# A change to a kernel

A Trainium2 kernel in Tile for eight cores. Each change is traced through the code before it is run; then its result is given, and at the end why.

## The inputs

From the reference program:

~~~python
D_MODEL = 1024
BATCH = 1
SEQ = 256
DEPTH = 2
CHUNK = 64
D_MIX = D_MODEL
POOL_WINDOWS = (2, 4, 8, 16)
N_POOL_GROUPS = len(POOL_WINDOWS)
D_POOL = D_MIX // 4
POOL_GC = D_POOL // N_POOL_GROUPS
D_SGU = D_MIX // 2
SGU_HEADS = 4
SGU_HD = D_SGU // SGU_HEADS
SGU_BLOCK = 128
D_CONV = D_MIX - D_POOL - D_SGU
CONV_W = 3
D_IN = D_POOL + 2 * D_SGU + 3 * D_CONV
SPLITS = (D_POOL, D_POOL + D_SGU, D_POOL + 2 * D_SGU, D_POOL + 2 * D_SGU + D_CONV, D_POOL + 2 * D_SGU + 2 * D_CONV)
D_FF = (7 * D_MODEL) // 2
N_EXPERTS = 8
TOP_K = 2
N_DENSE = (DEPTH + 1) // 2
N_MOE = DEPTH // 2
EPS = 1e-6
kernel_name = "hybrid_pool_sgu_shortconv_moe"
_drawn_inputs = setup_float32
def setup_float32(seed: int = 0) -> dict:
    key = jax.random.key(0)
    ks = jax.random.split(key, 24)
    def nrm(k, shape, scale):
        return jax.random.normal(k, shape, jnp.float32) * scale
    return {
        "x": nrm(ks[0], (BATCH, SEQ, D_MODEL), 1.0),
        "norm1_g": 1.0 + nrm(ks[1], (DEPTH, D_MODEL), 0.05),
        "w_in": nrm(ks[2], (DEPTH, D_MODEL, D_IN), D_MODEL ** -0.5),
        "pool_w": nrm(ks[3], (DEPTH, N_POOL_GROUPS, POOL_GC, POOL_GC), POOL_GC ** -0.5),
        "pool_scale": 1.0 + nrm(ks[4], (DEPTH, D_POOL), 0.1),
        "sgu_ln_g": 1.0 + nrm(ks[5], (DEPTH, D_SGU), 0.05),
        "sgu_ln_b": nrm(ks[6], (DEPTH, D_SGU), 0.02),
        "sgu_w": nrm(ks[7], (DEPTH, SGU_HEADS, SGU_BLOCK, SGU_BLOCK), SGU_BLOCK ** -0.5),
        "sgu_b": 1.0 + nrm(ks[8], (DEPTH, SGU_HEADS, SGU_BLOCK), 0.05),
        "conv_w": nrm(ks[9], (DEPTH, CONV_W, D_CONV), CONV_W ** -0.5),
        "group_g": 1.0 + nrm(ks[10], (DEPTH, D_MIX), 0.05),
        "w_out": nrm(ks[11], (DEPTH, D_MIX, D_MODEL), D_MIX ** -0.5),
        "norm2_g": 1.0 + nrm(ks[12], (DEPTH, D_MODEL), 0.05),
        "ffn_w_gate": nrm(ks[13], (N_DENSE, D_MODEL, D_FF), D_MODEL ** -0.5),
        "ffn_w_up": nrm(ks[14], (N_DENSE, D_MODEL, D_FF), D_MODEL ** -0.5),
        "ffn_w_down": nrm(ks[15], (N_DENSE, D_FF, D_MODEL), D_FF ** -0.5),
        "router_w": nrm(ks[16], (N_MOE, D_MODEL, N_EXPERTS), D_MODEL ** -0.5),
        "router_b": nrm(ks[17], (N_MOE, N_EXPERTS), 0.01),
        "moe_w_gate": nrm(ks[18], (N_MOE, N_EXPERTS, D_MODEL, D_FF), D_MODEL ** -0.5),
        "moe_w_up": nrm(ks[19], (N_MOE, N_EXPERTS, D_MODEL, D_FF), D_MODEL ** -0.5),
        "moe_w_down": nrm(ks[20], (N_MOE, N_EXPERTS, D_FF, D_MODEL), D_FF ** -0.5),
        "final_g": 1.0 + nrm(ks[21], (D_MODEL,), 0.05),
    }
def setup_float32(seed=0):
    import zlib
    import numpy as np
    out = dict(_drawn_inputs(seed))
    spreads = {}
    factors = {'sgu_ln_b': 3.386, 'router_b': 4.577}
    for name, (base, spread) in spreads.items():
        noise = np.random.default_rng([zlib.crc32(name.encode()), seed]).standard_normal(out[name].shape)
        drawn = base * np.exp(spread * noise) if base else spread * noise
        out[name] = __import__('jax').numpy.asarray(drawn.astype(out[name].dtype))
    for name, factor in factors.items():
        out[name] = (out[name] * factor).astype(out[name].dtype)
    return out
def setup_inputs():
    return {k: jnp.asarray(v).astype(jnp.bfloat16) for k, v in setup_float32(0).items()}
~~~

## The kernel

This version passes the check below. Parts that the changes do not touch are left out, as marked.

~~~python
import contextlib
import numpy as np
import ml_dtypes
import concourse.bass as bass
from concourse import mybir
G = [list(range(8))]
BF = mybir.dt.bfloat16
F32 = mybir.dt.float32
U32 = mybir.dt.uint32
AF = mybir.ActivationFunctionType
OP = mybir.AluOpType
EPS = 1e-6
CAP = 88
DEPTH = 3
DEEP = 6
FINE = 6
OVERFLOW = True
C8 = ("core_a", "core_b", "hbm")
C4 = ("core_a", "core_b")
def input_shard_spec():
    return {
        "pool_w": (None, C4, None, "hbm"),
        "pool_scale": (None, C8),
        "sgu_ln_g": (None, C8),
        "sgu_ln_b": (None, C8),
        "sgu_w": (None, C4, None, None),
        "sgu_b": (None, C4, None),
        "conv_w": (None, None, C8),
        "w_out": (None, None, C8),
        "norm2_g": (None, C8),
        "final_g": (C8,),
        "ffn_w_gate": (None, None, C8),
        "ffn_w_up": (None, None, C8),
        "ffn_w_down": (None, C8, None),
        "router_w": (None, C8, None),
        "moe_w_gate": (None, C8, None, None),
        "moe_w_up": (None, C8, None, None),
        "moe_w_down": (None, C8, None, None),
    }
def _tables():
    bf = ml_dtypes.bfloat16
    ident = np.eye(128, dtype=np.float32)
    ustrict = np.triu(np.ones((128, 128), np.float32), 1)
    ones = np.ones((128, 128), np.float32)
    ind3 = np.zeros((128, 4), np.float32)
    ind3[0:64, 0] = 1
# ... lines 47 to 56 left out
    iota = np.tile(np.arange(CAP, dtype=np.float32)[None], (128, 1))
    cb = np.concatenate([ident, ustrict, ones, ind3, ind24, ind8, iota], axis=1).astype(bf)
    band = np.zeros((8, 256, 256), np.float32)
    for c in range(8):
        w = 2 ** (c // 2 + 1)
        for i in range(256):
            lo = max(0, i - w + 1)
            band[c, lo:i + 1, i] = 1.0 / (i + 1 - lo)
            band[c, i, i] -= 1.0
# ... lines 66 to 69 left out
def kernel(tc, ins, outs):
# ... lines 71 to 76 left out
    NCH = 7
    FC = 512
    NCB = 644 + CAP
    NR = (256 + CAP - 1) // CAP - 1
    state = {"bulk": [], "depth": DEPTH}
    def bulk(o, s):
        d = nc.sync.dma_start(out=o, in_=s)
        if len(state["bulk"]) >= state["depth"]:
            tc.add_manual_dep(d.ins, state["bulk"][-state["depth"]].ins.name,
                              mybir.DependencyInfo(mybir.DependencyClass.Sync, mybir.DependencyReason.DATA),
                              reason="pace")
        state["bulk"].append(d)
    with contextlib.ExitStack() as es:
        P = es.enter_context(tc.sbuf_pool(name="persist", bufs=1))
        PS = es.enter_context(tc.psum_pool(name="pps", bufs=1))
        cnt = [0]
        def ps(shape, dt=F32, tag="ps"):
            cnt[0] += 1
            return PS.tile(shape, dt, name=f"ps{cnt[0]}", tag=tag, bufs=4)
        def pt_(shape, dt, name):
            return P.tile(shape, dt, name=name)
# ... lines 98 to 102 left out
        wd = [pt_([128, 4, 1024], BF, f"wd{i}") for i in range(6)]
        def load_chunk(i, gu=True, dn=True, fine=False):
            st = 1 if fine else 2
            for (t, src) in ((wg[i], "moe_w_gate"), (wu[i], "moe_w_up")) if gu else ():
                v = ins[src][0, 0].rearrange("(k p) f -> p k f", p=128)
                for k in range(0, 8, st):
                    bulk(t[:, k:k + st, :], v[:, k:k + st, i * FC:(i + 1) * FC])
            if not dn:
                return
            v = ins["moe_w_down"][0, 0].rearrange("(k p) f -> p k f", p=128)
            for k in range(4):
                for c in range(0, 1024, 512 * st):
                    bulk(wd[i][:, k, c:c + 512 * st], v[:, i * 4 + k, c:c + 512 * st])
        def carve(t, off, shape):
            n = int(np.prod(shape[1:]))
            v = t[:].rearrange("p a b -> p (a b)")[0:shape[0], off:off + n]
            if len(shape) == 3:
                v = v.rearrange("p (a b) -> p a b", a=shape[1])
            return v
        cb = pt_([128, 128], BF, "cb")
        cx = pt_([128, NCB - 128], BF, "cx")
        ident, ustrict, ones, ind3 = cb[:, 0:128], cx[:, 0:128], cx[:, 128:256], cx[:, 256:259]
        fi = pt_([128, 256 + CAP], F32, "fi")
        ind24, ind8, iota = fi[:, 0:128], fi[:, 128:256], fi[:, 256:256 + CAP]
        identf = pt_([128, 128], F32, "identf")
        bandt = pt_([128, 514], BF, "bandt")
        band = bandt[:, 0:512].rearrange("p (t i) -> p t i", t=2)
        pidt = pt_([128, 1], F32, "pidt")
        fgb = pt_([128, 128], BF, "fgb")
        rbb = pt_([128, 8], BF, "rbb")
        rw = pt_([128, 8], BF, "rw")
# ... lines 134 to 136 left out
        bufA = pt_([128, 8, 256], BF, "bufA")
        bufB = pt_([128, 8, 260], BF, "bufB")
        yrv = pt_([CAP, 8, 128], BF, "yrv")
        po = pt_([128, 8, 2, 128], BF, "po")
        lgr = pt_([128, 8, 2, 9], F32, "lgr")
        x3p = pt_([128, 256], F32, "x3p")
        R4 = "p r (t f) -> p r t f"
        yag = [bufA[:], bufA[:]]
        far = bufA[:]
        mo_recv = bufA[:].rearrange(R4, t=2)
        ob = bufA[:].rearrange("p r f -> p (r f)").rearrange("p (t d) -> p t d", t=2)
        xag = [bufB[:, :, 0:256], bufB[:, :, 0:256]]
        htok = bufB[:, :, 0:256].rearrange(R4, t=2)
        fin = bufB[:, :, 0:256].rearrange(R4, t=2)
        finss = bufB[:, :, 256:260].bitcast(F32)
        fs = po[:].rearrange("p r t f -> p r (t f)")
        pre = tc.sbuf_pool(name="pre", bufs=1)
        S = pre.__enter__()
        def sb(shape, dt, name, tag=None):
            return S.tile(shape, dt, name=name, tag=tag or name)
        W = [carve(wg[4], 0, [128, 8, 320]), carve(wd[4], 0, [128, 8, 320])]
# ... lines 158 to 165 left out
        def load_win(l):
            w = ins["w_in"][l].rearrange("(k p) c -> p k c", p=128)
            nc.sync.dma_start(out=W[l][:, :, 160:224], in_=w[:, :, bass.ds(pid * 64 + 768, 64)])
            nc.sync.dma_start(out=W[l][:, :, 224:288], in_=w[:, :, bass.ds((pid // 2) * 64, 64)])
            nc.sync.dma_start(out=W[l][:, :, 96:128], in_=w[:, :, bass.ds(pid * 32 + 1536, 32)])
            nc.sync.dma_start(out=W[l][:, :, 128:160], in_=w[:, :, bass.ds(pid * 32 + 1792, 32)])
            nc.sync.dma_start(out=W[l][:, :, 64:96], in_=w[:, :, bass.ds(pid * 32 + 1280, 32)])
            nc.sync.dma_start(out=W[l][:, :, 0:64], in_=w[:, :, bass.ds(pid * 64 + 256, 64)])
        def load_wo(l):
            w = ins["w_out"][l]
            nc.sync.dma_start(out=wo[l][0:64, :, :], in_=w[256:768, :].rearrange("(r p) c -> p r c", p=64))
            nc.sync.dma_start(out=wo[l][64:96, :, :], in_=w[0:256, :].rearrange("(r p) c -> p r c", p=32))
            nc.sync.dma_start(out=wo[l][96:128, :, :], in_=w[768:1024, :].rearrange("(r p) c -> p r c", p=32))
        sguw = sb([128, 2, 128], BF, "sguw")
        lnb = sb([128, 2, 64], BF, "lnb")
# ... lines 181 to 185 left out
        nc.scalar.dma_start(out=cb[:], in_=cb_d[:, 0:128])
        nc.sync.dma_start(out=xt[:, 0, :], in_=xv[:, 0, :])
        nc.scalar.dma_start(out=xt[:, 1, :], in_=xv[:, 1, :])
        load_win(0)
        nc.sync.dma_start(out=cx[:], in_=cb_d[:, 128:NCB])
        nc.sync.dma_start(out=bandt[:], in_=bp_d[bass.ds(pid, 1), :, :].rearrange("o p i -> p (o i)"))
        nc.gpsimd.dma_start(out=rows[13:15, 64:96], in_=ins["pool_scale"][:, :])
        nc.gpsimd.dma_start(out=rows[15:21, 64:96], in_=ins["conv_w"][:, :, :].rearrange("l w c -> (l w) c"))
# ... lines 194 to 199 left out
        gg_ = ins["group_g"]
        nc.sync.dma_start(out=rows[8:10, 0:64], in_=gg_[:, bass.ds(pid * 64 + 256, 64)])
        nc.sync.dma_start(out=rows[8:10, 64:128].rearrange("l (a c) -> l a c", a=2), in_=gg_[:, :].rearrange("l (a c) -> l a c", a=4)[:, 0:4:3, bass.ds(pid * 32, 32)])
        nc.sync.dma_start(out=rows[12:13, :], in_=ins["norm1_g"][1:2, bass.ds(pid * 128, 128)])
        load_wo(0)
        vg = ins["ffn_w_gate"][0].rearrange("(k p) f -> p k f", p=128)
# ... lines 206 to 214 left out
        load_wo(1)
        nc.gpsimd.dma_start(out=fgb[:], in_=ins["final_g"][:].partition_broadcast(128))
        nc.gpsimd.dma_start(out=rbb[:], in_=ins["router_b"][0].partition_broadcast(128))
        nc.gpsimd.dma_start(out=rw[:], in_=ins["router_w"][0])
        state["depth"] = FINE
        for i in range(4):
            load_chunk(i, fine=True)
        vst = [sb([128, 8, 2, 6], F32, f"vst{l}") for l in range(2)]
        yss = [sb([24, 256], F32, f"yss{l}") for l in range(2)]
        xss = [sb([8, 256], F32, f"xss{i}") for i in range(2)]
        nc.vector.memset(icol[:], 1.0 / 1024)
        nc.vector.memset(epst[:], EPS)
        es.callback(lambda: coll.__exit__(None, None, None))
        shared = [t[:] for t in vst + yss + xss + [bufA, bufB, yrv, lgr]]
        coll = tc.collective(replica_groups=G, shared_outs=shared, sems=16)
        cc = coll.__enter__()
        semi = iter(cc.sems)
        def bcast(dst, src, pat, kind="repeat"):
            s = next(semi)
            inc = cc.remote_dma_broadcast_einops(dst, src, remote_sem=s, **{kind: pat})
            cc.wait_inc(s, inc, acquire=[dst])
        def dep(a, b):
            tc.add_manual_dep(a.ins, b.ins.name, mybir.DependencyInfo(mybir.DependencyClass.NoSync, mybir.DependencyReason.SCHED_ONLY), reason="table order")
        def in_order(mark):
            last = {}
            for i in nc.cur_bb.bb.instructions[mark:]:
                if i.engine not in (mybir.EngineType.PE, mybir.EngineType.DVE, mybir.EngineType.Activation):
                    continue
                if i.engine in last:
                    tc.add_manual_dep(i, last[i.engine].name, mybir.DependencyInfo(mybir.DependencyClass.NoSync, mybir.DependencyReason.SCHED_ONLY), reason="program order")
                last[i.engine] = i
        tab = {"use": [], "ld": None}
        def A(*a, **k):
            i = nc.scalar.activation(*a, **k)
            if tab["ld"] is not None:
                dep(i, tab["ld"])
            tab["use"].append(i)
            return i
        def table(name):
            ld = nc.scalar.preload_act_table_set(name)
            for u in tab["use"]:
                dep(ld, u)
            tab["use"] = []
            tab["ld"] = ld
        RSQ = "abs_reciprocal_sqrt_and_small"
        SILU = "silu_and_others"
        table(RSQ)
        def rsqrt(dst, src):
            return A(dst, src, AF.Abs_reciprocal_sqrt, bias=epst[0:src.shape[0], 0:1])
        def scratch():
            cnt[0] += 1
            return ps([128, 256], tag="pd")
        kw = [None]
        def keepwarm(n, src, lhs=None):
            for _ in range(n):
                m = nc.tensor.matmul(kw[0][:, 0:src.shape[-1]], cb[0:src.shape[0], 0:128] if lhs is None else lhs, src, start=True, stop=True)
            return m
        wz = sb([128, 256], BF, "wz", tag="t3")
        nc.vector.memset(wz[:], 0.0)
        kw[0] = scratch()
        mark = len(nc.cur_bb.bb.instructions)
        keepwarm(12, wz[:], wz[:, 0:128])
        ss0 = sb([128, 2], F32, "ss0")
        r0 = sb([128, 2], F32, "r0")
        junk = po[:].rearrange("p r t f -> p (r t f)")[:, 0:1024]
        ptg = ps([128, 8], BF)
        nc.tensor.transpose(ptg[:], rowsg[:], ident[0:8, 0:8])
        cols1 = sb([128, 8], F32, "cols1")
        nc.vector.tensor_copy(cols1[:], ptg[:])
        cols = sb([128, 40], F32, "cols")
        gs = [cols[:, 10:11], cols[:, 11:12], cols[:, 12:13]]
        nc.gpsimd.tensor_copy(fi[:], cx[:, 260:260 + 256 + CAP])
        nc.gpsimd.tensor_copy(identf[:], ident)
        nc.gpsimd.tensor_copy(pidt[:], bandt[:, 512:513])
        dg = sb([128, 2, 128], F32, "dg", tag="t1")
# ... lines 290 to 296 left out
        def square(t):
            nc.scalar.activation(junk, xt[:, t, :], AF.Square, scale=1.0 / 32, accum_out=ss0[:, t:t + 1])
        def feed(k):
            pt = ps([128, 2, 128], BF)
            for t in range(2):
                nc.tensor.transpose(pt[:, t, :], xt[:, t, k * 128:(k + 1) * 128], ident)
            if k == 0:
                square(0)
            if k in (0, 2, 4, 5, 7):
                nc.vector.tensor_scalar(out=xT0[:, k, :], in0=pt[:].rearrange("p t f -> p (t f)"), scalar1=cols1[:, k:k + 1], scalar2=None, op0=OP.mult)
            else:
                nc.scalar.activation(xT0[:, k, :], pt[:].rearrange("p t f -> p (t f)"), AF.Copy, scale=cols1[:, k:k + 1])
            if k == 7:
                square(1)
                rsqrt(r0[:], ss0[:])
        def norm0():
            for t in range(2):
                nc.vector.tensor_scalar(out=dg[:, t, :], in0=ident, scalar1=r0[:, t:t + 1], scalar2=None, op0=OP.mult)
            nc.vector.tensor_tensor(out=ms0[:], in0=r0[:], in1=r0[:], op=OP.mult)
            return r0, ms0, rb0
        def between0():
            pb0 = ps([128, 256])
            for t in range(2):
                nc.tensor.matmul(pb0[:, t * 128:(t + 1) * 128], onesf[:], dg[:, t, :], start=True, stop=True)
            nc.vector.tensor_copy(rb0[:], pb0[:])
            ptr = ps([128, 40], BF)
            nc.tensor.transpose(ptr[:], rows[:], ident[0:40, 0:40])
            nc.vector.tensor_copy(cols[:], ptr[:])
            nc.gpsimd.tensor_tensor(out=dgw[64:96, :, :], in0=ident[64:96, 64:96].unsqueeze(1).broadcast_to([32, 6, 32]), in1=cols[64:96, 15:21].unsqueeze(2).broadcast_to([32, 6, 32]), op=OP.mult)
        WT = []
        def prep(l):
            pt = ps([128, 128], BF)
            nc.tensor.transpose(pt[:], sguw[:, l, :], ident)
            wt = sb([128, 128], BF, f"wt{l}")
            nc.vector.memset(wt[64:128, 0:64], 0.0)
            nc.scalar.copy(wt[0:64, :], pt[0:64, :])
            nc.scalar.copy(wt[64:128, 64:128], pt[64:128, 64:128])
            WT.append(wt)
# ... lines 335 to 337 left out
            def av(k):
                for t in range(2):
                    nc.tensor.matmul(pav[t], xT[:, k, t * 128:(t + 1) * 128], W[l][:, k, 160:288], start=(k == 0 and t == 0), stop=(k == 7 and t == 1))
# ... lines 341 to 363 left out
            def xc_():
                nc.vector.tensor_tensor(out=xc[96:128, :], in0=pT2[96:128, :], in1=rbc[96:128, :], op=OP.mult)
# ... lines 366 to 418 left out
            yT = sb([128, 256], BF, f"yT{l}", tag="yT")
# ... lines 420 to 439 left out
        def gather_x(i, xn, gcol):
# ... lines 441 to 453 left out
            def norm():
# ... lines 455 to 463 left out
                pb = ps([128, 256])
                pb_i = nc.tensor.matmul(pb[:], ind8[0:8, :], xss[i][:], start=True, stop=True)
                if i == 1:
                    dep(pb_i, pm_i)
                rb = sb([128, 256], F32, f"rb{i}", tag="rb")
                rsqrt(rb[:], pb[:])
                return rt, mt, rb
            return norm, xs
        x1 = mixer(0, xT0, norm0, xres, feed, between0)
        state["depth"] = DEEP
        load_chunk(4, dn=False)
        norm1, x1s = gather_x(0, x1, gs[0])
        act = sb([128, 4, 256], BF, "act")
        pdn = [ps([128, 2, 256], tag="pd") for m in range(4)]
        def ffn_down(f):
            n = 128 if f < 3 else 64
            for m in range(8):
                nc.tensor.matmul(pdn[m // 2][:, m % 2, :], fd[0:n, f, m * 128:(m + 1) * 128], act[0:n, f, :], start=(f == 0 and m % 2 == 0), stop=(f == 3 and m % 2 == 1))
        for f in range(4):
            n = 128 if f < 3 else 64
            pg = ps([128, 256])
            for k in range(8):
                lhs = ffw[:, k, f * 128:f * 128 + 128]
                nc.tensor.matmul(pg[:], lhs, xag[0][:, k, :], start=(k == 0), stop=(k == 7))
            if f == 0:
                _, _, rb1 = norm1()
                table(SILU)
            if f < 3:
                pu = ps([128, 256])
                for k in range(8):
                    nc.tensor.matmul(pu[:], ffw[:, k, 512 + f * 128:640 + f * 128], xag[0][:, k, :], start=(k == 0), stop=(k == 7))
                u_in, r_in = pu[:], rb1[:]
            else:
                u_in, r_in = pg[64:128, :], rb1[64:128, :]
            tg = sb([128, 256], F32, f"tg{f}", tag=f"t{1 + f % 2}")
# ... lines 499 to 506 left out
        for m in range(4):
            if m % 2 == 0:
                nc.vector.tensor_copy(fs[:, 2 * m:2 * m + 2, :], pdn[m][:])
            else:
                nc.scalar.copy(fs[:, 2 * m:2 * m + 2, :], pdn[m][:])
        bcast(far, fs, "R p S f -> S p R f", kind="rearrange")
        load_chunk(5)
        table(RSQ)
        kw[0] = scratch()
        keepwarm(8, fs[:, 7, :])
        prep(1)
        psum_r = ps([128, 256])
        nc.tensor.matmul(psum_r[:], identf[:], x1s[:], start=True, stop=False)
        for r in range(8):
            nc.tensor.matmul(psum_r[:], ident, far[:, r, :], start=False, stop=(r == 7))
        norm2, x2s = gather_x(1, psum_r, gs[2])
        x3 = mixer(1, xag[1], norm2, x2s)
        load_chunk(4, gu=False)
        xb = sb([128, 256], BF, "xb3", tag="xb")
        nc.vector.tensor_scalar(out=xb[:], in0=x3[:], scalar1=gs[1], scalar2=None, op0=OP.mult)
        sq = sb([128, 256], BF, "sq3", tag="sq")
        nc.scalar.activation(sq[:], x3[:], AF.Square)
        pl = ps([128, 2, 9])
        pt = ps([128, 2, 128], BF)
        for t in range(2):
            nc.tensor.matmul(pl[:, t, 0:8], xb[:, t * 128:(t + 1) * 128], rw[:], start=True, stop=True)
        for t in range(2):
            nc.tensor.matmul(pl[:, t, 8:9], sq[:, t * 128:(t + 1) * 128], icol[:], start=True, stop=True)
        for t in range(2):
            nc.tensor.transpose(pt[:, t, :], xb[:, t * 128:(t + 1) * 128], ident)
        ls = sb([128, 2, 9], F32, "ls")
        nc.vector.tensor_copy(ls[:], pl[:])
        bcast(lgr[:], ls[:], "R p t f -> S p R t f")
        hs = sb([128, 2, 128], BF, "hs")
        nc.scalar.copy(hs[:], pt[:])
        bcast(htok, hs[:], "R p t f -> S p R t f")
        nc.scalar.copy(x3p[:], x3[:])
        kw[0] = scratch()
        keepwarm(16, xb[:])
        in_order(mark)
        def pf(shape, name, dt=F32):
            return pt_(shape, dt, name)
        lsum = pf([128, 2, 9], "lsum")
        nc.vector.tensor_reduce(out=lsum[:], in_=lgr[:].rearrange("p r t f -> p t f r"), axis=mybir.AxisListType.X, op=OP.add)
        rt = pf([128, 2], "rt")
        rsqrt(rt[:], lsum[:, :, 8])
        table(SILU)
        lg = pf([128, 2, 8], "lg")
        m8 = pf([128, 2, 8], "m8")
        mi = pf([128, 2, 8], "mi", U32)
        for t in range(2):
            nc.vector.scalar_tensor_tensor(out=lg[:, t, :], in0=lsum[:, t, 0:8], scalar=rt[:, t:t + 1], in1=rbb[:], op0=OP.mult, op1=OP.add)
            nc.vector.max(out=m8[:, t, :], in_=lg[:, t, :])
            nc.vector.max_index(out=mi[:, t, :], in_max=m8[:, t, :], in_values=lg[:, t, :])
        sel = pf([128, 2, 2], "sel")
        nc.vector.tensor_scalar(out=sel[:], in0=mi[:, :, 0:2], scalar1=pidt[:], scalar2=None, op0=OP.is_equal)
        mkb = pf([128, 2], "mkb", BF)
        nc.vector.tensor_tensor(out=mkb[:], in0=sel[:, :, 0], in1=sel[:, :, 1], op=OP.add)
        ppos = ps([128, 3])
        nc.tensor.matmul(ppos[:, 0:1], ustrict, mkb[:, 0:1], start=True, stop=True)
        nc.tensor.matmul(ppos[:, 1:2], ones, mkb[:, 0:1], start=True, stop=False)
        nc.tensor.matmul(ppos[:, 1:2], ustrict, mkb[:, 1:2], start=False, stop=True)
        nc.tensor.matmul(ppos[:, 2:3], ones, mkb[:, 0:1], start=True, stop=False)
        nc.tensor.matmul(ppos[:, 2:3], ones, mkb[:, 1:2], start=False, stop=True)
        mr = pf([128, 2], "mr")
        nc.vector.tensor_tensor(out=mr[:], in0=mkb[:], in1=rt[:], op=OP.mult)
        pos = pf([128, 3], "pos")
        pos_i = nc.vector.tensor_copy(pos[:], ppos[:])
        gate = pf([128, 2, 2], "gate")
        wt_ = pf([128, 2], "wt_")
        cnti = pf([128, 1], "cnti", mybir.dt.int32)
        dep(nc.vector.tensor_copy(cnti[:], pos[:, 2:3]), pos_i)
        def gates(after):
            for j in range(2):
                dep(nc.vector.tensor_tensor(out=gate[:, :, j], in0=m8[:, :, j], in1=m8[:, :, 1 - j], op=OP.subtract), after)
            A(gate[:], gate[:], AF.Tanh, scale=0.5)
            nc.vector.tensor_scalar(out=gate[:], in0=gate[:], scalar1=0.5, scalar2=0.5, op0=OP.mult, op1=OP.add)
            wown = pf([128, 2, 2], "wown")
            nc.vector.tensor_tensor(out=wown[:], in0=gate[:], in1=sel[:], op=OP.mult)
            nc.vector.tensor_tensor(out=wt_[:], in0=wown[:, :, 0], in1=wown[:, :, 1], op=OP.add)
        def all_experts():
            mif = pf([128, 2, 2], "mif")
            nc.vector.tensor_copy(mif[:], mi[:, :, 0:2])
            oh = pf([128, 2, 2, 8], "oh")
            ohw = pf([128, 2, 2, 8], "ohw")
            for j in range(2):
                for t in range(2):
                    nc.vector.tensor_scalar(out=oh[:, j, t, :], in0=iota[:, 0:8], scalar1=mif[:, t, j:j + 1], scalar2=None, op0=OP.is_equal)
                    nc.vector.tensor_scalar(out=ohw[:, j, t, :], in0=oh[:, j, t, :], scalar1=gate[:, t, j:j + 1], scalar2=None, op0=OP.mult)
            mk8 = pf([128, 2, 8], "mk8", BF)
            nc.vector.tensor_tensor(out=mk8[:], in0=oh[:, 0], in1=oh[:, 1], op=OP.add)
            nc.vector.tensor_tensor(out=wt8[:], in0=ohw[:, 0], in1=ohw[:, 1], op=OP.add)
            return mk8
        def positions(mk8):
            pp8 = ps([128, 2, 8])
            nc.tensor.matmul(pp8[:, 0, :], ustrict, mk8[:, 0, :], start=True, stop=True)
            nc.tensor.matmul(pp8[:, 1, :], ones, mk8[:, 0, :], start=True, stop=False)
            nc.tensor.matmul(pp8[:, 1, :], ustrict, mk8[:, 1, :], start=False, stop=True)
            nc.vector.tensor_copy(pos8[:], pp8[:])
        pos8 = pf([128, 2, 8], "pos8")
        wt8 = pf([128, 2, 8], "wt8")
        nc.gpsimd.memset(po[:], 0.0)
        pre.__exit__(None, None, None)
        L = es.enter_context(tc.sbuf_pool(name="late", bufs=1, reuse_waits="tile"))
        wg.append(L.tile([128, 8, FC], BF, name="wg6"))
        wu.append(L.tile([128, 8, FC], BF, name="wu6"))
        wd.append(L.tile([128, 4, 1024], BF, name="wd6"))
        load_chunk(6)
        M = L
        last_sg = [None]
        sw8T = M.tile([CAP, 8, 2, 128], BF, name="sw8T")
        def select(tag, after=None):
            ssel = M.tile([128, 2, CAP], BF, name="ssel" + tag, tag="ssel", bufs=1)
            for t in range(2):
                ss_i = nc.vector.tensor_scalar(out=ssel[:, t, :], in0=iota, scalar1=pos[:, t:t + 1], scalar2=mr[:, t:t + 1], op0=OP.is_equal, op1=OP.mult)
            hsel = M.tile([128, 8, CAP], BF, name="hsel" + tag, bufs=1)
            for q in range(2):
                pgt = ps([128, 4, CAP])
                for kk in range(4):
                    for t in range(2):
                        nc.tensor.matmul(pgt[:, kk, :], htok[:, q * 4 + kk, t, :], ssel[:, t, :], start=(t == 0), stop=(t == 1))
                if q == 0:
                    nc.vector.tensor_copy(hsel[:, 0:4, :], pgt[:])
                else:
                    nc.scalar.copy(hsel[:, 4:8, :], pgt[:])
            if after is not None:
                after(ss_i)
            return hsel
        def hidden(i, hsel):
            pg = ps([128, 4, CAP])
            pu = ps([128, 4, CAP])
            for f in range(4):
                for k in range(8):
                    nc.tensor.matmul(pg[:, f, :], wg[i][:, k, f * 128:(f + 1) * 128], hsel[:, k, :], start=(k == 0), stop=(k == 7))
            for f in range(4):
                for k in range(8):
                    nc.tensor.matmul(pu[:, f, :], wu[i][:, k, f * 128:(f + 1) * 128], hsel[:, k, :], start=(k == 0), stop=(k == 7))
            sg = M.tile([128, 4, CAP], BF, name="sg", bufs=2)
            last_sg[0] = A(sg[:], pg[:], AF.Silu)
            a = M.tile([128, 4, CAP], BF, name="a", bufs=2)
            for hh in range(2):
                nc.vector.tensor_tensor(out=a[:, hh * 2:hh * 2 + 2, :], in0=sg[:, hh * 2:hh * 2 + 2, :], in1=pu[:, hh * 2:hh * 2 + 2, :], op=OP.mult)
            return a
        def down(i, a, py, first, last):
            for f in range(4):
                for m in range(8):
                    nc.tensor.matmul(py[m // 4][:, m % 4, :], wd[i][:, f, m * 128:(m + 1) * 128], a[:, f, :],
                                     start=(first and f == 0 and m % 4 == 0), stop=(last and f == 3 and m % 4 == 3))
        def y_copy(tag, py):
            yT_ = M.tile([128, 8, CAP], BF, name="yT" + tag, bufs=1)
            nc.vector.tensor_copy(yT_[:, 0:4, :], py[0][:])
            nc.scalar.copy(yT_[:, 4:8, :], py[1][:])
            return yT_
        def swt_of(e):
            swt = M.tile([128, 2, CAP], BF, name="swt", bufs=2)
            for t in range(2):
                nc.vector.tensor_scalar(out=swt[:, t, :], in0=iota, scalar1=pos8[:, t, e:e + 1], scalar2=wt8[:, t, e:e + 1], op0=OP.is_equal, op1=OP.mult)
            return swt
        def combine_weights(e, swt):
            pst = ps([CAP, 2, 128], BF)
            for t in range(2):
                nc.tensor.transpose(pst[:, t, :], swt[:, t, :], ident)
            nc.scalar.copy(sw8T[:, e], pst[:])
        hsel = select("", gates)
        def overflow_round():
            nc.vector.tensor_scalar(out=pos[:, 0:2], in0=pos[:, 0:2], scalar1=-float(CAP), scalar2=None, op0=OP.add)
            hso = select("o")
            swt = M.tile([128, 2, CAP], BF, name="swto", tag="swt", bufs=2)
            for t in range(2):
                nc.vector.tensor_scalar(out=swt[:, t, :], in0=iota, scalar1=pos[:, t:t + 1], scalar2=wt_[:, t:t + 1], op0=OP.is_equal, op1=OP.mult)
            pst = ps([CAP, 2, 128], BF)
            for t in range(2):
                nc.tensor.transpose(pst[:, t, :], swt[:, t, :], ident)
            swT = M.tile([CAP, 2, 128], BF, name="swT", bufs=1)
            nc.vector.tensor_copy(swT[:], pst[:])
            pyo = [ps([128, 4, CAP], tag="pd") for h in range(2)]
            for i in range(NCH):
                down(i, hidden(i, hso), pyo, i == 0, i == NCH - 1)
            yTo = y_copy("o", pyo)
            ybo = M.tile([CAP, 1024], BF, name="ybo", tag="yb", bufs=1)
            for h in range(2):
                pyt = ps([CAP, 512], BF)
                for m in range(4):
                    nc.tensor.transpose(pyt[:, m * 128:(m + 1) * 128], yTo[:, h * 4 + m, :], ident)
                nc.scalar.copy(ybo[:, h * 512:(h + 1) * 512], pyt[:])
            for h in range(2):
                for t in range(2):
                    pc = ps([128, 4, 128])
                    nc.tensor.matmul(pc[:].rearrange("p a b -> p (a b)"), swT[:, t, :], ybo[:, h * 512:(h + 1) * 512], start=True, stop=True)
                    dst = po[:, h * 4:(h + 1) * 4, t, :]
                    nc.vector.tensor_tensor(out=dst, in0=dst, in1=pc[:], op=OP.add)
        count = nc.values_load(cnti[0:1, 0:1], min_val=0, max_val=256)
        mark = len(nc.cur_bb.bb.instructions)
        py = None
        acts = {}
        for i in range(NCH - 1):
            if i == 0:
                mk8 = all_experts()
            sw = [swt_of(e) for e in (2 * i - 2, 2 * i - 1)] if 1 <= i <= 4 else []
            acts[i] = hidden(i, hsel)
            if i == 0:
                positions(mk8)
                py = [ps([128, 4, CAP], tag="pd") for h in range(2)]
            else:
                down(i - 1, acts[i - 1], py, i == 1, False)
            for j, w in enumerate(sw):
                combine_weights(2 * i - 2 + j, w)
        down(NCH - 2, acts[NCH - 2], py, False, True)
        yT_ = y_copy("", py)
        L6 = NCH - 1
        a6 = hidden(L6, hsel)
        py2 = [ps([CAP, 512], tag="pd") for h in range(2)]
        for h in range(2):
            for m in range(4):
                nc.tensor.matmul(py2[h][:, m * 128:(m + 1) * 128], yT_[:, h * 4 + m, :], ident, start=(m == 0), stop=False)
        for f in range(4):
            for h in range(2):
                nc.tensor.matmul(py2[h][:], a6[:, f, :], wd[L6][:, f, h * 512:(h + 1) * 512], start=False, stop=(f == 3))
        yb = M.tile([CAP, 1024], BF, name="yb", bufs=1)
        nc.vector.tensor_copy(yb[:, 0:512], py2[0][:])
        nc.scalar.copy(yb[:, 512:1024], py2[1][:])
        in_order(mark)
        if OVERFLOW:
            kf = ps([128, 256 + CAP])
            for _ in range(5):
                nc.tensor.matmul(kf[:], identf[:], fi[:], start=True, stop=True)
            with tc.If(count > CAP):
                with tc.For_i(0, NR):
                    overflow_round()
        mark = len(nc.cur_bb.bb.instructions)
        bcast(yrv[:], yb[:].rearrange("p (S f) -> p S f", S=8), "R p S f -> S p R f", kind="rearrange")
        bcast(mo_recv, po[:], "R p S t f -> S p R t f", kind="rearrange")
        tab["use"], tab["ld"] = [], None
        table(RSQ)
        px4 = [ps([128, 128]) for t in range(2)]
        for t in range(2):
            nc.tensor.matmul(px4[t][:], x3p[:, t * 128:(t + 1) * 128], identf[:], start=True, stop=False)
        for t in range(2):
            for e in range(8):
                nc.tensor.matmul(px4[t][:], sw8T[:, e, t, :], yrv[:, e, :], start=False, stop=False)
        for t in range(2):
            for r in range(8):
                nc.tensor.matmul(px4[t][:], ident, mo_recv[:, r, t, :], start=False, stop=(r == 7))
        x4g = M.tile([128, 260], BF, name="x4g")
        j4 = M.tile([128, 2, 128], F32, name="j4")
        for t in range(2):
            nc.vector.tensor_tensor(out=x4g[:, t * 128:(t + 1) * 128], in0=px4[t][:], in1=fgb[:], op=OP.mult)
            nc.scalar.activation(j4[:, t, :], px4[t][:], AF.Square, scale=1.0 / 32, accum_out=x4g[:, 256 + 2 * t:258 + 2 * t].bitcast(F32))
        bcast(bufB[:].bitcast(U32), x4g[:].bitcast(U32), "R p f -> S p R f")
        fs_ = M.tile([128, 2], F32, name="fs_")
        nc.vector.tensor_reduce(out=fs_[:], in_=finss.rearrange("p r t -> p t r"), axis=mybir.AxisListType.X, op=OP.add)
        rsqrt(fs_[:], fs_[:])
        in_order(mark)
        obv = [ob[:, t, :].rearrange("p (r f) -> p r f", r=8) for t in range(2)]
        nc.vector.tensor_scalar(out=obv[0], in0=fin[:, :, 0, :], scalar1=fs_[:, 0:1], scalar2=None, op0=OP.mult)
        nc.scalar.activation(obv[1][:, 0:5, :], fin[:, 0:5, 1, :], AF.Copy, scale=fs_[:, 1:2])
        nc.vector.tensor_scalar(out=obv[1][:, 5:8, :], in0=fin[:, 5:8, 1, :], scalar1=fs_[:, 1:2], scalar2=None, op0=OP.mult)
        for t in range(2):
            (nc.sync if t == 0 else nc.scalar).dma_start(out=out[0, t * 128:(t + 1) * 128, :], in_=ob[:, t, :])
~~~

## The check

Each version is built for the chip and then run in the instruction-level simulator with its race detector on. The run must end, and the outputs must be finite and agree with the reference within bounds. A version can fail by a data race, a semaphore race, a deadlock, NaN or inf, wrong values, a read of memory that it has not written, or a refusal by the build. The simulator fills memory that was never written with NaN and refuses most reads of bytes that still belong to an earlier tile. Tile gives a tile its slot at its first write; tiles of one tag take their slots in the order in which the code first writes them, while other ready work may be reordered; a deadlock over slots is found when the kernel is built. The race detector takes semaphore waits and drains, with what follows from them, as order. Queue order serves between TensorE's matmuls and transposes, except in the row-tile case below; on another engine it does not order a compute instruction's write after an earlier compute instruction's read, whatever the distance. It also counts as data races, when nothing orders them, two engines on one PSUM bank and 32-partition quadrant, reads included; two matmuls from different row tiles of one tiling mode into one bank and quadrant; and two Pool instructions in which different Q7 cores both read or both write the same 16 partitions, the cores being counted from each operand's start partition. A wait on an engine's compute instruction covers its earlier compute instructions. Most reads of SBUF or PSUM bytes last written under another tensor's name are refused, padding included.

## Change 1, to the kernel above

~~~diff
--- before.py
+++ after.py
@@ -14,7 +14,6 @@
 DEPTH = 3
 DEEP = 6
 FINE = 6
-OVERFLOW = True
 C8 = ("core_a", "core_b", "hbm")
 C4 = ("core_a", "core_b")
 def input_shard_spec():
@@ -229,8 +228,8 @@
         coll = tc.collective(replica_groups=G, shared_outs=shared, sems=16)
         cc = coll.__enter__()
         semi = iter(cc.sems)
-        def bcast(dst, src, pat, kind="repeat"):
-            s = next(semi)
+        def bcast(dst, src, pat, kind="repeat", sem=None):
+            s = sem if sem is not None else next(semi)
             inc = cc.remote_dma_broadcast_einops(dst, src, remote_sem=s, **{kind: pat})
             cc.wait_inc(s, inc, acquire=[dst])
         def dep(a, b):
@@ -562,20 +561,17 @@
         nc.vector.tensor_scalar(out=sel[:], in0=mi[:, :, 0:2], scalar1=pidt[:], scalar2=None, op0=OP.is_equal)
         mkb = pf([128, 2], "mkb", BF)
         nc.vector.tensor_tensor(out=mkb[:], in0=sel[:, :, 0], in1=sel[:, :, 1], op=OP.add)
-        ppos = ps([128, 3])
+        ppos = ps([128, 2])
         nc.tensor.matmul(ppos[:, 0:1], ustrict, mkb[:, 0:1], start=True, stop=True)
         nc.tensor.matmul(ppos[:, 1:2], ones, mkb[:, 0:1], start=True, stop=False)
         nc.tensor.matmul(ppos[:, 1:2], ustrict, mkb[:, 1:2], start=False, stop=True)
-        nc.tensor.matmul(ppos[:, 2:3], ones, mkb[:, 0:1], start=True, stop=False)
-        nc.tensor.matmul(ppos[:, 2:3], ones, mkb[:, 1:2], start=False, stop=True)
         mr = pf([128, 2], "mr")
         nc.vector.tensor_tensor(out=mr[:], in0=mkb[:], in1=rt[:], op=OP.mult)
-        pos = pf([128, 3], "pos")
+        pos = pf([128, 2], "pos")
         pos_i = nc.vector.tensor_copy(pos[:], ppos[:])
         gate = pf([128, 2, 2], "gate")
         wt_ = pf([128, 2], "wt_")
         cnti = pf([128, 1], "cnti", mybir.dt.int32)
-        dep(nc.vector.tensor_copy(cnti[:], pos[:, 2:3]), pos_i)
         def gates(after):
             for j in range(2):
                 dep(nc.vector.tensor_tensor(out=gate[:, :, j], in0=m8[:, :, j], in1=m8[:, :, 1 - j], op=OP.subtract), after)
@@ -598,11 +594,16 @@
             nc.vector.tensor_tensor(out=wt8[:], in0=ohw[:, 0], in1=ohw[:, 1], op=OP.add)
             return mk8
         def positions(mk8):
-            pp8 = ps([128, 2, 8])
+            pp8 = ps([128, 3, 8])
             nc.tensor.matmul(pp8[:, 0, :], ustrict, mk8[:, 0, :], start=True, stop=True)
             nc.tensor.matmul(pp8[:, 1, :], ones, mk8[:, 0, :], start=True, stop=False)
             nc.tensor.matmul(pp8[:, 1, :], ustrict, mk8[:, 1, :], start=False, stop=True)
-            nc.vector.tensor_copy(pos8[:], pp8[:])
+            for t in range(2):
+                nc.tensor.matmul(pp8[:, 2, :], ones, mk8[:, t, :], start=(t == 0), stop=(t == 1))
+            nc.vector.tensor_copy(pos8[:], pp8[:, 0:2, :])
+            mx = pf([128, 1], "mx")
+            nc.vector.tensor_reduce(out=mx[:], in_=pp8[:, 2, :], axis=mybir.AxisListType.X, op=OP.max)
+            nc.vector.tensor_copy(cnti[:], mx[:])
         pos8 = pf([128, 2, 8], "pos8")
         wt8 = pf([128, 2, 8], "wt8")
         nc.gpsimd.memset(po[:], 0.0)
@@ -619,7 +620,7 @@
             ssel = M.tile([128, 2, CAP], BF, name="ssel" + tag, tag="ssel", bufs=1)
             for t in range(2):
                 ss_i = nc.vector.tensor_scalar(out=ssel[:, t, :], in0=iota, scalar1=pos[:, t:t + 1], scalar2=mr[:, t:t + 1], op0=OP.is_equal, op1=OP.mult)
-            hsel = M.tile([128, 8, CAP], BF, name="hsel" + tag, bufs=1)
+            hsel = M.tile([128, 8, CAP], BF, name="hsel" + tag, tag="hsel", bufs=1)
             for q in range(2):
                 pgt = ps([128, 4, CAP])
                 for kk in range(4):
@@ -653,7 +654,7 @@
                     nc.tensor.matmul(py[m // 4][:, m % 4, :], wd[i][:, f, m * 128:(m + 1) * 128], a[:, f, :],
                                      start=(first and f == 0 and m % 4 == 0), stop=(last and f == 3 and m % 4 == 3))
         def y_copy(tag, py):
-            yT_ = M.tile([128, 8, CAP], BF, name="yT" + tag, bufs=1)
+            yT_ = M.tile([128, 8, CAP], BF, name="yT" + tag, tag="yT", bufs=1)
             nc.vector.tensor_copy(yT_[:, 0:4, :], py[0][:])
             nc.scalar.copy(yT_[:, 4:8, :], py[1][:])
             return yT_
@@ -683,7 +684,7 @@
             for i in range(NCH):
                 down(i, hidden(i, hso), pyo, i == 0, i == NCH - 1)
             yTo = y_copy("o", pyo)
-            ybo = M.tile([CAP, 1024], BF, name="ybo", tag="yb", bufs=1)
+            ybo = M.tile([CAP, 1024], BF, name="ybo", bufs=1)
             for h in range(2):
                 pyt = ps([CAP, 512], BF)
                 for m in range(4):
@@ -695,7 +696,6 @@
                     nc.tensor.matmul(pc[:].rearrange("p a b -> p (a b)"), swT[:, t, :], ybo[:, h * 512:(h + 1) * 512], start=True, stop=True)
                     dst = po[:, h * 4:(h + 1) * 4, t, :]
                     nc.vector.tensor_tensor(out=dst, in0=dst, in1=pc[:], op=OP.add)
-        count = nc.values_load(cnti[0:1, 0:1], min_val=0, max_val=256)
         mark = len(nc.cur_bb.bb.instructions)
         py = None
         acts = {}
@@ -706,6 +706,7 @@
             acts[i] = hidden(i, hsel)
             if i == 0:
                 positions(mk8)
+                count = nc.values_load(cnti[0:1, 0:1], min_val=0, max_val=256)
                 py = [ps([128, 4, CAP], tag="pd") for h in range(2)]
             else:
                 down(i - 1, acts[i - 1], py, i == 1, False)
@@ -726,40 +727,45 @@
         nc.vector.tensor_copy(yb[:, 0:512], py2[0][:])
         nc.scalar.copy(yb[:, 512:1024], py2[1][:])
         in_order(mark)
-        if OVERFLOW:
-            kf = ps([128, 256 + CAP])
-            for _ in range(5):
-                nc.tensor.matmul(kf[:], identf[:], fi[:], start=True, stop=True)
-            with tc.If(count > CAP):
-                with tc.For_i(0, NR):
-                    overflow_round()
-        mark = len(nc.cur_bb.bb.instructions)
-        bcast(yrv[:], yb[:].rearrange("p (S f) -> p S f", S=8), "R p S f -> S p R f", kind="rearrange")
-        bcast(mo_recv, po[:], "R p S t f -> S p R t f", kind="rearrange")
-        tab["use"], tab["ld"] = [], None
-        table(RSQ)
-        px4 = [ps([128, 128]) for t in range(2)]
-        for t in range(2):
-            nc.tensor.matmul(px4[t][:], x3p[:, t * 128:(t + 1) * 128], identf[:], start=True, stop=False)
-        for t in range(2):
-            for e in range(8):
-                nc.tensor.matmul(px4[t][:], sw8T[:, e, t, :], yrv[:, e, :], start=False, stop=False)
-        for t in range(2):
-            for r in range(8):
-                nc.tensor.matmul(px4[t][:], ident, mo_recv[:, r, t, :], start=False, stop=(r == 7))
-        x4g = M.tile([128, 260], BF, name="x4g")
-        j4 = M.tile([128, 2, 128], F32, name="j4")
-        for t in range(2):
-            nc.vector.tensor_tensor(out=x4g[:, t * 128:(t + 1) * 128], in0=px4[t][:], in1=fgb[:], op=OP.mult)
-            nc.scalar.activation(j4[:, t, :], px4[t][:], AF.Square, scale=1.0 / 32, accum_out=x4g[:, 256 + 2 * t:258 + 2 * t].bitcast(F32))
-        bcast(bufB[:].bitcast(U32), x4g[:].bitcast(U32), "R p f -> S p R f")
-        fs_ = M.tile([128, 2], F32, name="fs_")
-        nc.vector.tensor_reduce(out=fs_[:], in_=finss.rearrange("p r t -> p t r"), axis=mybir.AxisListType.X, op=OP.add)
-        rsqrt(fs_[:], fs_[:])
-        in_order(mark)
-        obv = [ob[:, t, :].rearrange("p (r f) -> p r f", r=8) for t in range(2)]
-        nc.vector.tensor_scalar(out=obv[0], in0=fin[:, :, 0, :], scalar1=fs_[:, 0:1], scalar2=None, op0=OP.mult)
-        nc.scalar.activation(obv[1][:, 0:5, :], fin[:, 0:5, 1, :], AF.Copy, scale=fs_[:, 1:2])
-        nc.vector.tensor_scalar(out=obv[1][:, 5:8, :], in0=fin[:, 5:8, 1, :], scalar1=fs_[:, 1:2], scalar2=None, op0=OP.mult)
-        for t in range(2):
-            (nc.sync if t == 0 else nc.scalar).dma_start(out=out[0, t * 128:(t + 1) * 128, :], in_=ob[:, t, :])
+        tsem = [next(semi) for _ in range(3)]
+        def tail(dense):
+            mark = len(nc.cur_bb.bb.instructions)
+            tab["use"], tab["ld"] = [], None
+            bcast(yrv[:], yb[:].rearrange("p (S f) -> p S f", S=8), "R p S f -> S p R f", kind="rearrange", sem=tsem[0])
+            if dense:
+                bcast(mo_recv, po[:], "R p S t f -> S p R t f", kind="rearrange", sem=tsem[1])
+            table(RSQ)
+            px4 = [ps([128, 128]) for t in range(2)]
+            for t in range(2):
+                nc.tensor.matmul(px4[t][:], x3p[:, t * 128:(t + 1) * 128], identf[:], start=True, stop=False)
+            for t in range(2):
+                for r in range(8 if dense else 0):
+                    nc.tensor.matmul(px4[t][:], ident, mo_recv[:, r, t, :], start=False, stop=False)
+                for e in range(8):
+                    nc.tensor.matmul(px4[t][:], sw8T[:, e, t, :], yrv[:, e, :], start=False, stop=(e == 7))
+            x4g = M.tile([128, 260], BF, name="x4g", tag="x4g", bufs=1)
+            j4 = M.tile([128, 2, 128], F32, name="j4", tag="j4", bufs=1)
+            ss4 = M.tile([128, 2], F32, name="ss4", tag="ss4", bufs=1)
+            for t in range(2):
+                nc.vector.tensor_tensor(out=x4g[:, t * 128:(t + 1) * 128], in0=px4[t][:], in1=fgb[:], op=OP.mult)
+            for t in range(2):
+                nc.scalar.activation(j4[:, t, :], px4[t][:], AF.Square, scale=1.0 / 32, accum_out=ss4[:, t:t + 1])
+            nc.vector.tensor_copy(x4g[:, 256:260].bitcast(F32), ss4[:])
+            bcast(bufB[:].bitcast(U32), x4g[:].bitcast(U32), "R p f -> S p R f", sem=tsem[2])
+            fs_ = M.tile([128, 2], F32, name="fs_", tag="fs_", bufs=1)
+            nc.vector.tensor_reduce(out=fs_[:], in_=finss.rearrange("p r t -> p t r"), axis=mybir.AxisListType.X, op=OP.add)
+            rsqrt(fs_[:], fs_[:])
+            in_order(mark)
+            obv = [ob[:, t, :].rearrange("p (r f) -> p r f", r=8) for t in range(2)]
+            nc.vector.tensor_scalar(out=obv[0], in0=fin[:, :, 0, :], scalar1=fs_[:, 0:1], scalar2=None, op0=OP.mult)
+            nc.scalar.activation(obv[1][:, 0:5, :], fin[:, 0:5, 1, :], AF.Copy, scale=fs_[:, 1:2])
+            nc.vector.tensor_scalar(out=obv[1][:, 5:8, :], in0=fin[:, 5:8, 1, :], scalar1=fs_[:, 1:2], scalar2=None, op0=OP.mult)
+            for t in range(2):
+                (nc.sync if t == 0 else nc.scalar).dma_start(out=out[0, t * 128:(t + 1) * 128, :], in_=ob[:, t, :])
+        with tc.If(count < CAP + 1) as fits:
+            tail(False)
+        with fits.Else():
+            tab["use"], tab["ld"] = [], None
+            with tc.For_i(0, NR):
+                overflow_round()
+            tail(True)
~~~

### Trace

1. The hunks, in order.
   - `OVERFLOW` is deleted.
   - `bcast` gains `sem=`.
   - `ppos` and `pos` shrink from 3 columns to 2. Two matmul lines and the old `cnti` copy go.
   - `positions` gets `pp8` [128,3,8], a third group, `mx`, and a new `cnti` write.
   - `hsel` and `yT` get explicit tags with one buffer. `ybo` leaves tag "yb".
   - `values_load` moves into trip `i == 0`, after `mark`.
   - The five `kf` matmuls go.
   - `tail(dense)` is traced twice, under `If` and `Else`, on three shared semaphores. `x4g`, `j4`, `fs_` are tagged and `ss4` is new. The x3p, mo_recv, yrv sum is reordered. The overflow loop runs only under `Else`.

2. `ppos`/`pos`. Does any reader still use column 2? `select` reads `pos[:, t:t + 1]` with t = 0, 1, and `overflow_round` updates `pos[:, 0:2]`. The only reader of `pos[:, 2:3]` was the removed copy. `pos_i` is left unused. Deleting `OVERFLOW` leaves no use either, since the `if OVERFLOW` went with it.

3. `pp8`. 3*8*4 = 96 bytes fit one bank. The groups run in turn: row 0 start/stop, row 1 start, then add, row 2 start at t = 0 and add at t = 1. Could the `start` for row 2 spoil row 1? The Trainium skill (PSUM) says `first_mm` clears the bits of the whole bank and quadrants, not data. Row 1 is finished and gets no further add, so its values stay. Row 2 becomes the column sum of `mk8[:,0,:] + mk8[:,1,:]`, the token count per expert on every partition. The masks are 0 or 1 and the sums at most 256, exact in fp32.

4. `tensor_reduce` reads `pp8[:, 2, :]`, [128,8], over X with max into `mx` [128,1]. It is one PSUM input on VectorE, fp32, and legal. Then `cnti` (int32) is copied from `mx`. Both are whole writes before `values_load(cnti[0:1, 0:1])`, with a tracked dependency. `mx` costs 32 bytes a partition in the persistent pool (4 of data, padded), where `mif` and `oh` are likewise allocated at this point.

5. Can the cores take different branches? The old count was each core's own expert count, taken from `sel` against `pidt`. The new one is the maximum over eight experts of `oh`, from `mi`, from `lg`. `lg` comes from `lgr`, broadcast to all cores with slots by source, and from replicated `rbb`. The same operations in the same order give the same bits, so every core gets the same `count`. This matters because the exchanges now sit inside the branch. A per-core count would hang some core; the maximum removes that.

6. `values_load` now lies between `mark` and `in_order(mark)`. Does a program-order edge contradict a data edge? PE order is hidden(0), positions, the register load, then hidden(1) and `down(0)` in trip 1. The load waits for `cnti`, which waits on DVE for the reduce, which waits for PE matmuls already issued. DVE issues the `hidden(0)` products, then `pos8`, `mx`, `cnti`, then its load. `sg` on ACT precedes them all. Every edge points forward, so there is no cycle. It can stall engines, a cost in time only.

7. Tags. `hselo` now takes the slot of `hsel`. The last read of `hsel` is `hidden(L6, hsel)`, traced before the `If`; `hso` is first written in the loop. `yT_` is last read by the transposing matmuls into `py2`, also before the `If`; `yTo` comes after. Both slots are free in time. `yb` is read by `bcast(yrv...)` in both tails, after `overflow_round`. A `ybo` in its slot would be a hazard, and the diff gives it its own tag, so that wait does not arise. Space: two [.,8,88] bf16 tiles are saved, 2*1408 = 2816 bytes, against at most 2048 for `ybo` and a few bytes for `ss4`. The pool does not grow.

8. Loop arithmetic. NR = (256+87)//88 - 1 = 343//88 - 1 = 2. Trip 1 shifts by 88 and serves positions 88 to 175; trip 2 shifts again and serves 176 to 263. Position 255 is the largest possible. A core without overflow now runs the loop too: its chosen positions are below 88, become negative, match no `iota` value, and give zero `ssel` and `swt`. Unchosen tokens have `mr` and `wt_` zero. Its `po` stays at the memset zeros, so the peers add zero. The branch test `count < CAP + 1` is count <= 88, the exact complement of the old `count > CAP`.

9. `tail(False)` omits the `po` exchange. Is that sum needed? With every count at most 88, `po` is zero everywhere, so nothing is lost. `ob` is a view of `bufA`. Its earlier contents were read in mixer 1, and no peer sends to `bufA` in this branch. The `ob` writes are local and tracked.

10. Semaphores. `tsem` takes three from `semi` once; the old tail also took three, so the total of 16 is unchanged. At run time one branch executes, so each is incremented by one exchange and waited on once. Could `wait_inc` in the second branch be counted on top of the first at build time? The lines pass `inc` from their own broadcast and show no running total; the printed code cannot decide the builder's accounting. No executed wait is visibly satisfiable by two exchanges.

11. Does a peer overwrite `bufB` while `htok` is read in the loop? `bcast(bufB...)` stays after `overflow_round` in the `Else`, and a sender must have received `yrv` and `mo_recv` from every core first. The `mo_recv` exchange comes after that core's loop, whose last round feeds `po`. `htok` reads in `select("o")` are upstream of `po` through `hidden` and `down`. In the fitting branch, `hsel` precedes `yb`, which precedes `yrv`. The order holds.

12. The sum in `px4`. Each tile has its own bank, start on the first x3p matmul, then 8 adds (or none), then 8 with `stop=(e == 7)`. A second start in the column range is absent. K = 88 rows for `sw8T`, `yrv`, as before; all eight e are written in trips 1 to 4.

13. `ss4` is fp32 [128,2], its columns written by two ACT accumulators, then copied by DVE into `x4g[:, 256:260].bitcast(F32)`: 4 bf16 = 2 fp32, offset 512 bytes, aligned. Columns 0 to 255 come from the two products. The U32 read of 260 columns finds all bytes written. DVE and ACT both read each `px4` bank; Tile serializes a bank between two engines.

14. `in_order` in `tail` uses `nc.cur_bb` with a `mark` taken in the same block, after the loop for `Else`. `tab` is reset in each branch, and `table(RSQ)` precedes the `rsqrt` in both. The loop's Silu runs on the SILU set, which is active when `Else` is entered. `Else` directly follows its `If`. The removed `kf` matmuls were read by nobody.

15. Weighing: no fault is found in the printed lines. The riskiest new access is the exchange placed in a runtime branch on shared semaphores. It is closed by `nc.vector.tensor_reduce(out=mx[:], in_=pp8[:, 2, :], ...)`, which makes `count` common to all cores. The remainder is the builder's handling of semaphores and tags across `If`/`Else`. The forecast is a pass.

Verdict before the run: it passes the check (chance of passing: 75 in 100).

### Result

The version passed the check.

## Why change 1 passed

A near version deadlocked:

~~~text
concourse.bass_interp.DeadlockException: Deadlock detected!
Tile ybo_2674 (needed by I-1903, BassTileLoopBlock from kernel.py::769) is waiting for a slot of tag 'yb' of pool 'late' (bufs=1); all of that tag's slots are held by yb_1858.
If the tiles on a line above must be live at the same time, raise bufs= for their tag or give some of them another tag.
Core 0 deadlocked waiting for tile slot ybo_2674 (space=SB, bytes=262144, tag=Some("yb_late_1002")) in instruction I-1903
Core 0, ins I-2701, InstRemoteDMABroadcastHostgenTriggerAnt from kernel.py::233 deadlocked waiting for instruction I-2692, InstTensorTensor from kernel.py::698 to complete in instruction I-2701
[cut]
~~~

From that version to this one:

~~~diff
--- before.py
+++ after.py
@@ -621,5 +621,5 @@
             for t in range(2):
                 ss_i = nc.vector.tensor_scalar(out=ssel[:, t, :], in0=iota, scalar1=pos[:, t:t + 1], scalar2=mr[:, t:t + 1], op0=OP.is_equal, op1=OP.mult)
-            hsel = M.tile([128, 8, CAP], BF, name="hsel" + tag, bufs=1)
+            hsel = M.tile([128, 8, CAP], BF, name="hsel" + tag, tag="hsel", bufs=1)
             for q in range(2):
                 pgt = ps([128, 4, CAP])
@@ -655,5 +655,5 @@
                                      start=(first and f == 0 and m % 4 == 0), stop=(last and f == 3 and m % 4 == 3))
         def y_copy(tag, py):
-            yT_ = M.tile([128, 8, CAP], BF, name="yT" + tag, bufs=1)
+            yT_ = M.tile([128, 8, CAP], BF, name="yT" + tag, tag="yT", bufs=1)
             nc.vector.tensor_copy(yT_[:, 0:4, :], py[0][:])
             nc.scalar.copy(yT_[:, 4:8, :], py[1][:])
@@ -685,5 +685,5 @@
                 down(i, hidden(i, hso), pyo, i == 0, i == NCH - 1)
             yTo = y_copy("o", pyo)
-            ybo = M.tile([CAP, 1024], BF, name="ybo", tag="yb", bufs=1)
+            ybo = M.tile([CAP, 1024], BF, name="ybo", bufs=1)
             for h in range(2):
                 pyt = ps([CAP, 512], BF)
~~~

The easiest place to break was the slot of `yb`. `yb` is written before the `If`. Its last reader, `bcast(yrv[:], yb[:]...)`, now stands inside `tail`, and in the `Else` arm that comes after the `For_i` holding `overflow_round`. If `ybo` shared tag "yb" with one buffer, the loop would need a slot that `yb` frees only after the loop, which is a cycle.

The line that prevents it is `ybo = M.tile([CAP, 1024], BF, name="ybo", bufs=1)`, without `tag="yb"`. The near version kept the tag. Its message says `ybo_2674`, needed by the `BassTileLoopBlock`, waits for tag 'yb' (bufs=1), held by `yb_1858`. The broadcast trigger I-2701, waiting for the add I-2692, is probably the exchange of `po`.

The starting kernel also had `tag="yb"`. There the broadcast stood outside the `If` and needed only `yb`, so Tile could place it first and free the slot; this is likely, as no schedule is printed.

Arms with different semaphore totals are also sound. `cc.wait_inc` executes nothing here: it only declares a count, and this core's later accesses of the buffers in `acquire=` wait for it. A dependent inside an arm waits for that arm's own count, and the join pads the arm that announced less, here `tail(False)` on `tsem[1]`. `nc.vector.tensor_reduce(out=mx[:], in_=pp8[:, 2, :], axis=mybir.AxisListType.X, op=OP.max)` gives every core the same branch, so no core waits for a `po` exchange that its peers skip.

On a chip. No chip run of this version is shown, and a pass in the simulator leaves that open.

The trace in hindsight. The forecast was right. Step 7 decided it: `yb` is still live across the overflow loop and `ybo` has its own tag. It called sharing "a hazard" without naming the cycle, and step 15 ranked the exchange in the branch above it.

One phrase in step 7 is false: `yb` read "in both tails, after `overflow_round`". Only `tail(True)` follows the loop; the `If` arm runs `tail(False)` with no loop.

Its space figures hold: 2 * 1408 = 2816 bytes against 2048 for `ybo` and 32, padded, for `ss4`.

Step 10 is false where it says that each semaphore "is incremented by one exchange and waited on once": `tail(False)` has no exchange on `tsem[1]`, and `cc.wait_inc` is a declaration, not an executed wait. Its open doubt is settled by the rule for arms and by the pass. Step 9 rests partly on left-out lines, such as the reads of `bufA` in `mixer`.

To carry over. When the last reader of a tile moves into a runtime branch behind a loop, check each tile first written in that loop for a shared tag with too few buffers. The reader can then no longer be scheduled ahead of the branch to free the slot.
